# Modulated block: convolution branches, gated mix and SwiGLU feed-forward

A Trainium2 kernel in Tile, and a series of changes to it. Each change is traced through the code, then its result is given.

The kernel keeps features on the partitions and handles 1024 tokens as two 512-column halves. Most weight products are done as the seven products "1265734" on 2×2 blocks; they accumulate in PSUM banks x, y and z, which VectorE and ScalarE evacuate. Units in plan load weight blocks into raw tiles and split them into wh and wl, up to AHEAD = 2 units before the product that uses them. Row sums of squares are built by vector adds and accumulating DMAs, then summed over partitions by a matmul with ones. Tile derives the semaphores from tile accesses and gives slots per tag, while `tc.issue_after` adds issue order on one engine.

## The inputs

The reference program's inputs, by name, type and shape:

~~~text
x: float32 [1, 1024, 1024]
c: float32 [1, 1024]
w_ada: float32 [1, 1024, 6144]
b_ada: float32 [1, 6144]
norm_mix_g: float32 [1, 1024]
w_in: float32 [1, 1024, 7168]
conv_short_w: float32 [1, 3, 1024]
w_short_out: float32 [1, 1024, 1024]
conv_conf_w: float32 [1, 31, 1024]
conv_conf_b: float32 [1, 1024]
conf_ln_g: float32 [1, 1024]
conf_ln_b: float32 [1, 1024]
w_conf_out: float32 [1, 1024, 1024]
w_o: float32 [1, 1024, 1024]
norm_ffn_g: float32 [1, 1024]
w_ffn_in: float32 [1, 1024, 5632]
w_ffn_out: float32 [1, 2816, 1024]
final_norm_g: float32 [1024]
~~~

## The kernel

This version passes the check below. Parts that the changes do not touch are left out, as marked.

~~~python
from contextlib import ExitStack, contextmanager
import numpy as np
import concourse.bass as bass
import concourse.tile as tile
from concourse import mybir
from concourse._compat import with_exitstack
F32 = mybir.dt.float32
F32R = mybir.dt.float32r
AF = mybir.ActivationFunctionType
ALU = mybir.AluOpType
P = 128
D = 1024
T = 1024
H = 512
KC = D // P
DFF = 2816
FC = DFF // P
SK = 3
CK = 31
EPS = 1e-6
LN_EPS = 1e-5
V_GMIX, V_GFFN, V_GFIN, V_LNG, V_LNB, V_CB = (8 * i for i in range(6))
V_SW = 48
V_CW = V_SW + SK * KC
V_ADA = V_CW + CK * KC
NV = V_ADA + 48
ADA_ORDER = [b for k in range(KC) for b in (8 + k, k)] + list(range(16, 48))
LEAD = 7
GATES = 3
BEGUN = 2
WHOLE = 3
CLOCK = (10, 3, (5,), 9, 4)
KEPT = 3
SECOND = [*range(KC - KEPT, KC), *range(KC - KEPT)]
SQ_PARTS = (4, 2, 2)
X1_AT = 5
SUM_AT = (X1_AT + 1, 1)
AHEAD = 2
NORM_2_AT = (1, "5")
NORM_2_ROWS = {(1, "5"): (0, 1, 2, 3), (0, "3"): (4,), (1, "3"): (5, 6, 7)}
PAIRS = [
# ... lines 42 to 44 left out
GATED = 10
CONV_FROM, CONV_DUALS = 1.0, 11.06
OD_EARLY = 0.2
NORM_AT = (1, 2)
RSTD_AT = 3
LAG = 2
APART = 3
POOL_LAST = (1, 4, 7)
PRODUCTS = "1265734"
CONF_ORDER = [(d, m) for m in "1256" for d in range(2)] + [(0, "3"), (0, "7"), (0, "4"), (1, "7"), (1, "4"), (1, "3")]
MIX_ORDER = [(d, m) for m in "1267453" for d in range(2)]
MOD_FROM = 16
SUM_LAG, PITCH = 3, 16
COPY_AT = lambda n, d: n % 2 == 0
ADD_AT = lambda n, d: n < 20 or d >= 10
MOD_LATE, MOD_YA, MOD_MIX = (30, 40), range(1, 11), range(4, 10)
GROUPS = 3, 4, 4
FIRST = [sum(GROUPS[:g]) for g in range(len(GROUPS))]
PIECES = [(0, 512), (512, 256), (768, 256)]
LAST_PRODUCTS = "12674"
FILL = 120
@with_exitstack
def block_kernel(ctx: ExitStack, tc: tile.TileContext, x0, xT, c, vecs, ada, w_first, w_plain, w_duals,
                 w_short, w_conf, w_o, w_fi, w_fo0, w_fo1, outT):
    nc = tc.nc
    def pool(name, bufs, **kw):
        return ctx.enter_context(tc.tile_pool(name=name, bufs=bufs, **kw))
    def open_pool(name, bufs, stack=None, **kw):
        p = tc.tile_pool(name=name, bufs=bufs, reuse_waits="tile", **kw)
        return p, (stack.enter_context(p) if stack else p.__enter__())
    def close(*pools):
        for p, _ in reversed(pools):
            p.__exit__(None, None, None)
# ... lines 78 to 90 left out
    def ps_tile(name):
        return psp.tile([P, H], F32, tag="ps", name=name)
    def ps2_tile(name):
        return ps2p.tile([P, H], F32, tag="ps2", name=name)
    def hl_tile(name, dt=F32R):
        return tp.tile([P, H], dt, tag="t", name=name)
    def s_tile(name, dt=F32):
        return hl_tile(name, dt)
    def g_tile(name):
        return gsp.tile([P, H], F32, tag="gs", name=name)
    def f32(t):
        return t.bitcast(F32)
    halves = (slice(0, H), slice(H, T))
    nc.gpsimd.memset(fill.tile([P, FILL], F32, name="fill"), 0.0)
    vec = cp.tile([P, NV], F32, name="vec")
    cs = cp.tile([P, D], F32, name="cs")
    ones = cp.tile([P, P], F32, name="ones")
    nc.vector.memset(ones, 1.0)
    ones_c = cp.tile([P, P], F32R, name="ones_c")
    nc.gpsimd.memset(f32(ones_c), 1.0)
    eps1 = cp.tile([P, 1], F32, name="eps1")
    nc.vector.memset(eps1, EPS)
    eps2 = cp.tile([P, 1], F32, name="eps2")
    nc.vector.memset(eps2, LN_EPS)
    mod = cp.tile([P, 48], F32, name="mod")
    naff1 = cp.tile([P, KC], F32, name="naff1")
    aff2 = cp.tile([P, KC], F32, name="aff2")
    ng = cp.tile([P, V_LNG], F32, name="ng")
    wsum = cp.tile([P, CK // 2 * KC], F32, name="wsum")
    def col(base, k):
        return vec[:, base + k : base + k + 1]
    def modc(i):
        return mod[:, i : i + 1]
    raws = [rawp] * 2 + [rawbp] * 2 + [rawp]
    def raw_tile(n=1024, home=None):
        if home is None:
            raws.append(raws.pop(0))
        return (home or raws[-1]).tile([P, 1024], F32, tag="raw", name="raw")[:, :n]
# ... lines 129 to 135 left out
    def weights(src, n=1024, after=(), lo_engine=nc.vector):
        return split_w(load(src, n), n, after, lo_engine)
    def split_w(raw, n, after=(), lo_engine=nc.vector):
        wh = whp.tile([P, 1024], F32R, tag="wh", name="wh")[:, :n]
        wl = wlp.tile([P, 1024], F32R, tag="wl", name="wl")[:, :n]
# ... lines 141 to 149 left out
    def dual_units(mats, n, early=0, eng=nc.vector):
        a = {}
        def get(*blocks):
            for b in blocks:
                a[b] = load(mats[("11", "12", "21", "22").index(b)], n)
        def sums(which, after=None):
            if "1" in which:
                a["s1"] = a["22"] if early == 2 else raw_tile(n)
                dual_units.home = raws[-1]
                eng.tensor_tensor(a["s1"], a["21"], a["22"], ALU.add)
            with tc.issue_after(after) if after else ExitStack():
                if "3" in which:
                    eng.tensor_tensor(a["21"], a["21"], a["11"], ALU.add)
                if "2" in which:
                    dual_units.ins = eng.tensor_tensor(a["11"], a["11"], a["s1"], ALU.add).ins
        def begin():
            a["s2"] = s2p.tile([P, T], F32, tag="x1", name="s2")[:, :n]
            with tc.issue_after(load.ins):
                nc.sync.dma_start(a["s2"], mats[0])
            yield
            for b in (2, 3):
                nc.gpsimd.dma_start(a["s2"], mats[b], accum_op=ALU.add)
            yield
        def unit_begun(m):
            get(*{"1": ("11",), "2": ("12",), "5": ("21", "22"), "7": ("11", "12"), "4": ("22",)}.get(m, ()))
            if m == "5":
                sums("1")
            elif m == "7":
                sums("3")
                eng.tensor_tensor(a["12"], a["12"], a["s2"], ALU.add)
            return split_w(a[{"1": "11", "2": "12", "6": "s2", "5": "s1", "7": "21", "3": "12", "4": "22"}[m]], n, (), eng)
        def unit(m, after=None):
            if "s2" in a:
                return unit_begun(m)
            if early == 2:
                get(*{"1": ("11",), "2": ("12",), "6": ("21", "22", "11"), "3": ("12",), "4": ("22",)}.get(m, ()))
            elif early:
                get(*{"1": ("11",), "2": ("12", "21", "22", "11")}.get(m, ()))
            elif m == "1":
                get("11", "12", "21", "22")
            if m in "12":
                w = split_w(a["1" + m], n, (), eng)
                if eng is nc.gpsimd:
                    sums("13" if m == "1" else "2")
                return w
            if m == "6" and eng is not nc.gpsimd:
                sums("132", after)
            if m == "3":
                eng.tensor_tensor(a["12"], a["12"], a["11"], ALU.add)
            return split_w(a[{"6": "11", "5": "s1", "7": "21", "3": "12", "4": "22"}[m]], n, (), eng)
        return {m: (lambda *after, m=m: unit(m, *after)) for m in PRODUCTS} | {"begin": begin()}
    def apart_units(mats, eng, on_eng=PRODUCTS, after=None):
        a = {}
        def add(out, x, y):
            unit.eng.tensor_tensor(out, x, y, ALU.add)
            return out
        def get(b):
            return load(mats[("11", "12", "21", "22").index(b)])
# ... lines 208 to 280 left out
    class Summed:
        def __init__(self, name, mats):
            self.a = dict(zip(("11", "12", "21", "22"), mats))
            self.s = {m: dram.tile([P, T + PITCH], F32, name=f"{name}_{m}")[:, :T] for m in "6573"}
        def copy(self, m):
            nc.sync.dma_start(self.s[m], self.a[{"5": "22", "7": "11", "6": "11", "3": "12"}[m]])
# ... lines 287 to 308 left out
    def units_of(n, d, after=None):
        return {m: (lambda m=m: summed[n, d].unit(m, (split.act, split.ins) if after and m not in after else ())) for m in PRODUCTS}
# ... lines 311 to 353 left out
    def next_w():
        fetch(ahead[0] + 1)
        return ready.pop(0)
# ... lines 357 to 372 left out
    def affine(dst, k, sc, gains, g):
        nc.vector.scalar_tensor_tensor(
            out=dst[:, k : k + 1], in0=modc(sc + k), scalar=1.0, in1=gains[:, g + k : g + k + 1],
            op0=ALU.add, op1=ALU.mult,
        )
# ... lines 378 to 388 left out
    def col_block(w, act, hs, name, ks):
# ... lines 390 to 392 left out
        return outs
    def product(banks, m, t, evac=None, between=None, y_tile=ps2_tile, z_tile=ps_tile, onto="", by_k=False):
        w = next_w()
        b = {"1": "x", "6": "x", "7": "x", "4": "x", "2": "y", "5": "z", "3": "z"}[m]
        n = len(t)
        if by_k:
            for k in range(n):
                for p in range(2):
                    c0 = (p * n + k) * P
                    mm3([banks[b, p]], slice(c0, c0 + P), w, [t[k]], m not in onto and k == 0, k == n - 1, m in onto)
            for p in range(2):
                evac(p, m, banks[b, p])
            return
        for p in range(2):
            if (b, p) not in banks:
                banks[b, p] = {"x": ps_tile, "y": y_tile, "z": z_tile}[b](b)
            ps = banks[b, p]
            for k in range(n):
                c0 = (p * n + k) * P
                mm3([ps], slice(c0, c0 + P), w, [t[k]], m in "125" and m not in onto and k == 0, k == n - 1, m in "6734" + onto)
            if evac:
                evac(p, m, ps)
            if between and p == 0:
                between()
# ... lines 417 to 425 left out
    def t_pair(name):
        return hl_tile(name + "h"), hl_tile(name + "l")
    def t_split(src, hi, lo, negative=False):
        if negative:
            t_split.act = nc.scalar.activation(hi, src, AF.Copy, scale=-1.0).ins
            t_split.ins = minus(lo, src, f32(hi))
            return
        t_split.act = nc.scalar.copy(hi, src).ins
        t_split.ins = nc.vector.tensor_tensor(lo, src, f32(hi), ALU.subtract).ins
    def minus(out, a, b):
        return nc.vector.scalar_tensor_tensor(out=out, in0=a, scalar=-1.0, in1=b, op0=ALU.mult, op1=ALU.subtract).ins
    def onto(a, b):
        return nc.gpsimd.dma_start(a, b, accum_op=ALU.add).ins
    def rstd_start(ss, eps, name, n=H, tile_of=g_tile):
# ... lines 440 to 443 left out
    def rstd_end(ss, eps, r, t, exp):
        nc.vector.scalar_tensor_tensor(out=t, in0=r, scalar=-0.5, in1=r, op0=ALU.mult, op1=ALU.mult)
        nc.vector.scalar_tensor_tensor(out=t, in0=ss, scalar=eps, in1=t, op0=ALU.add, op1=ALU.mult)
        rstd_end.ins = nc.vector.scalar_tensor_tensor(out=r, in0=t, scalar=1.5, in1=r, op0=ALU.add, op1=ALU.mult).ins
        return r
# ... lines 449 to 457 left out
    def load_rsqrt(ins):
        with tc.issue_after(ins):
            act = nc.scalar.activation(cp.tile([P, 1], F32, name="rs"), ones[:, :1], AF.Abs_reciprocal_sqrt)
        load_rsqrt.ins = act.ins
# ... lines 462 to 480 left out
    def first_operands(act, n=2):
        return [(second_w(i), act(i)) for i in range(n)]
# ... lines 483 to 525 left out
    def parts_sum(out, hl):
        for t in hl:
            nc.tensor.matmul(out, ones_c, t, start=t is hl[0], stop=t is hl[-1])
    def norm_start(acc, name, n=H, tile_of=g_tile, ss_tile=ps_tile):
        ss = ss_tile("ss")
        acc = acc if isinstance(acc, list) else [acc]
        for t in acc:
            norm_start.ins = nc.tensor.matmul(ss[:, :n], ones, t, start=t is acc[0], stop=t is acc[-1]).ins
        return rstd_start(ss, eps1, name, n, tile_of)
    u = []
    gate_dram = {(b, j): dram.tile([P, T], F32, name=f"gate_{b}{j}") for b in "ab" for j in range(KC)}
    def uc_tile(name, n=T + CK - 1, dt=F32):
        return ucp.tile([P, T + CK - 1], dt, tag="uc", name=name)[:, :n]
# ... lines 539 to 554 left out
    crow = diffp.tile([P, T + CK - 1], F32, tag="diff", name="diff")[:1, :D]
# ... lines 556 to 561 left out
    nc.scalar.activation(cp.tile([P, 1], F32, name="si"), ones[:, :1], AF.Silu)
# ... lines 563 to 616 left out
    def act_x(k, h=0):
        nonlocal rx_0, rx_1
        if h == 0:
            with ExitStack() as after:
# ... lines 621 to 624 left out
                for i in range(2 * k, 2 * k + 2):
                    modulation(i, ucp.tile([P, T + CK - 1], F32, tag="uc", name="ada")[:, :D])
# ... lines 627 to 662 left out
    KH = KC // 2
    sc = [None] * KC
    q_dram = {}
    def q_store(j):
        q_dram[j] = dram.tile([P, T], F32, name=f"q{j}")
        nc.sync.dma_start(q_dram[j], sc[j])
# ... lines 669 to 679 left out
    def plus(out, ps, b):
        plus.ins = nc.vector.tensor_tensor(out, ps, b, ALU.add).ins
    def times(out, a, b):
        plus.ins = nc.vector.tensor_tensor(out, a, b, ALU.mult).ins
    def minus_times(out, a, b):
        plus.ins = nc.vector.scalar_tensor_tensor(out=out, in0=a, scalar=-1.0, in1=b, op0=ALU.mult, op1=ALU.mult).ins
# ... lines 686 to 708 left out
        def bring(i):
            nc.scalar.copy(banks["x", i], st[i]["c"][0])
        def evac(i, m, ps):
            plus.ins = None
            read(i, m, ps)
            if plus.ins:
                late_by = 2 * max(0, d - GATED + 1)
                reads.append((d + (2 * (PRODUCTS.index(m) - late_by) + i + 1) / (2 * len(PRODUCTS)), plus.ins))
# ... lines 717 to 772 left out
    m1 = diffp.tile([P, T + CK - 1], F32, tag="diff", name="m1")
# ... lines 774 to 779 left out
    def part_stores():
        while held:
            d, p, t = held.pop(0)
            part_dram[d, p] = dram.tile([P, H], F32, name=f"part{d}{p}")
# ... lines 784 to 792 left out
    def gate_of(d, p, ps):
        gate(*PAIRS[2 * d + p][1], 0, ps)
# ... lines 795 to 814 left out
    def acts(n):
        for _ in range(n):
            act_x(order_1.pop(0), 1)
# ... lines 818 to 900 left out
    cv_dram = [dram.tile([P, T], F32, name=f"cv{j}") for j in range(KC)]
    NE = (T + CK - 1) // 2
    TAPS = CK // 2 * 3
    def conv_at(j):
        return CONV_FROM + j * CONV_DUALS / KC
    def lo_at(t):
        at = 5 * (t - 1) if t < BEGUN + 1 else 5 * BEGUN + 7 * (t - BEGUN - 1)
        return pool_los[min(int(at) + 5, len(pool_los) - 1)]
    def read_at(t):
        return max((r for r in reads if r[0] <= t), key=lambda r: r[0])[1]
    def copy_at(t):
        return max((r for r in copies if r[0] <= max(t, copies[0][0])), key=lambda r: r[0])[1]
    def conv(j):
        eo = u[j].rearrange("p (n two) -> p n two", two=2)
        ev, od = eo[:, :, 0], eo[:, :, 1]
        diff = diffp.tile([P, T + CK - 1], F32, tag="diff", name="diff")
# ... lines 917 to 933 left out
        def both(s):
            return col(V_CW + 2 * s * KC, j) if s == CK // 2 else wsum[:, s * KC + j : s * KC + j + 1]
# ... lines 936 to 960 left out
    def ln_mean():
        mu = []
        for h in range(2):
            mps = ps2_tile("mu")
            nc.tensor.matmul(mps, ones, tot[h], start=True, stop=True)
            mu.append(hl_tile(f"mu{h}", dt=F32))
            nc.scalar.activation(mu[h], mps, AF.Copy, scale=1.0 / D)
        return mu
    sqs = [None, None]
    def ln_square(j):
# ... lines 971 to 973 left out
        for h in range(2):
            with tc.issue_after(split_w.lo):
                nc.vector.tensor_tensor(cv[j][:, halves[h]], cv[j][:, halves[h]], mu[h], ALU.subtract)
            sq = g_tile("sq")
            nc.scalar.activation(sq, cv[j][:, halves[h]], AF.Square, scale=1.0 / 32.0)
            if j == 0:
                sqs[h] = sq
            else:
                nc.vector.tensor_tensor(sqs[h], sqs[h], sq, ALU.add)
    def ln_rstd(sqs):
        rs = []
        for h, hl in enumerate([parts(t) for t in sqs]):
            var = ps2_tile("var")
            with tc.issue_after(mm3.ins):
# ... lines 988 to 990 left out
    win_banks.append({(b, p): ring[i][p] for b, i in (("x", 2), ("y", 1), ("z", 0)) for p in range(2)})
    win_banks += [{(b, p): ring[(d + i) % 3][p] for i, b in enumerate("xyz") for p in range(2)}
                  for d in range(BEGUN + 1, GATED)]
    win_banks += [{(b, p): ring[i][p] for b, i in (("x", (d + 1 - GATED) % 2), ("z", 2)) for p in range(2)}
# ... lines 995 to 997 left out
    for d, m in win_order:
        if (d, m) == (n_duals - 2, PRODUCTS[-2]):
            q_steps.pop(0)()
        if d + 1 >= GATED and d + 1 < n_duals:
            if m == PRODUCTS[-3]:
# ... lines 1003 to 1006 left out
        if d + 1 < BEGUN and m == PRODUCTS[-1]:
            for p in range(2):
                nc.scalar.copy(win_banks[d + 1]["x", p], m1[2 * (d + 1) + p])
        with tc.issue_after(mm3.ins) if (d, m) == (0, "6") else ExitStack():
            if BEGUN < d < GATED and m == "1":
                ahead[0] = AHEAD
            product(win_banks[d], m, th[m], win_evacs[d], onto="2")
            ahead[0] = AHEAD
            if BEGUN < d < GATED and m == "1":
# ... lines 1016 to 1020 left out
        if (d, m) == (0, PRODUCTS[-1]):
            for h in range(2):
                tot.append(hl_tile(f"tot{h}", dt=F32))
                nc.gpsimd.memset(tot[h], 0.0)
        if win_order.index((d, m)) >= len(win_order) - 7:
            q_steps.pop(0)()
        with tc.issue_after(load.ins), tc.issue_after(split_w.lo):
            sums_step(win_order.index((d, m)), d)
        if m == "5":
            for n in range(2 * (BEGUN < d < GATED)):
                with tc.issue_after(short_conv.ins):
                    modulation_of(MOD_FROM + n_mod, load(ada[MOD_FROM + n_mod], home=dual_units.home))
                n_mod += 1
    assert not to_add
    while late:
        late.pop(0)()
    later, whole = list(range(*MOD_LATE)), []
    def late_modulation(behind, more, tile_of):
        if whole:
            with tc.issue_after(behind):
                modulation_of(*whole.pop())
        if more and later:
            whole.append((later.pop(0), tile_of()))
            with tc.issue_after(load.ins):
                nc.sync.dma_start(whole[0][1], ada[whole[0][0]])
    tz = {m: [None] * KH for m in PRODUCTS}
    t2z = [None] * KH
    def z_of(k, h):
        return cv[k][:, halves[h]]
# ... lines 1050 to 1053 left out
    def z_split(m, k, src, negative=False):
        tz[m][k] = split(src, hl_tile, "z" + m, negative)
    def z_first(k):
        act_b(k, 0)
        z_split("12"[k // KH], k % KH, z_of(k, 0))
# ... lines 1059 to 1062 left out
    def z_6(k):
        act_b(k + KH, 1)
        t2z[k] = hl_tile("t2z", F32)
        minus(t2z[k], z_of(k, 0), z_of(k + KH, 1))
        z_split("6", k, t2z[k])
    def z_7(k):
        nc.vector.tensor_tensor(z_of(k, 1), z_of(k + KH, 1), z_of(k, 1), ALU.subtract)
        z_split("7", k, z_of(k, 1))
    def z_4(k):
        minus(z_of(k + KH, 0), t2z[k], z_of(k + KH, 0))
        z_split("4", k, z_of(k + KH, 0))
# ... lines 1074 to 1083 left out
        def evac(i, m, ps):
            if m == "1":
                if d == 1:
                    banks["y", i] = ps2_tile("y")
                nc.scalar.copy(banks["y", i], ps)
            elif m in "65":
                st[m, i] = s_tile("vz")
                nc.scalar.copy(st[m, i], ps)
            elif m == "2":
                with tc.issue_after(split_w.lo):
                    out(i, 0, 0, times, ps)
            elif m == "7":
                z = ps2_tile("z")
                plus(z, ps, st["5", i])
                out(i, 1, 1, minus_times, z)
            elif m == "3":
                plus(ps, ps, st["6", i])
                out(i, 0, 1, times, ps)
            else:
                out(i, 1, 0, minus_times, ps)
        return evac
    def gates_a(d, m):
        row, h = {"2": (0, 0), "7": (1, 1), "3": (0, 1), "4": (1, 0)}.get(m, (0, None))
        for i in range(2 * (h is not None)):
            j = 4 * d + 2 * i + row
            ma[j, h] = s_tile(f"ma{j}{h}")
            (nc.scalar if m == "2" else nc.sync).dma_start(ma[j, h], gate_dram["a", j][:, halves[h]])
    ya_banks = [{(bank, p): ring[(1 + n) % 3][p] for bank, n in (("x", 2 * d), ("y", 1), ("z", 1)) for p in range(2)}
                for d in range(2)]
    ya_evacs = [ya_evac(d, banks) for d, banks in enumerate(ya_banks)]
    for i, (d, m) in enumerate(ya_order):
        gates_a(d, m)
        product(ya_banks[d], m, tq[m], ya_evacs[d], onto="2")
        if q_steps:
            q_steps.pop(0)()
        if i in MOD_YA:
            late_modulation(
                split_w.lo, i % 2, lambda: diffp.tile([P, T + CK - 1], F32, tag="diff", name="ada")[:, :T]
# ... lines 1122 to 1129 left out
        elif i > KC + 2:
            z_first(i - KC - 2)
    tm = {m: [None] * KH for m in PRODUCTS}
    t2m = [None] * KH
    def tm_split(m, k, src, negative=False):
        tm[m][k] = split(src, hl_tile, "mg" + m, negative)
    def yb_evac(d, banks):
        st = {}
        def out(i, row, h, op, src):
            j = 4 * d + 2 * i + row
            g = gbs.pop((j, h))
            op(g, src, g)
            by_dma = d == 0 and (row, h) != (1, 0) or (row, h) == (0, 0)
            if not by_dma:
                nc.vector.tensor_tensor(ma[j, h], ma[j, h], g, ALU.add)
            if (row, h) == (1, 0):
                tm_split("12"[d], j % KH, ma[j, h])
            elif by_dma:
                nc.gpsimd.dma_start(ma[j, h], g, accum_op=ALU.add)
        def evac(i, m, ps):
            if m == "1":
                nc.scalar.copy(banks["y", i], ps)
            elif m in "65":
                st[m, i] = s_tile("vz")
                nc.scalar.copy(st[m, i], ps)
            elif m == "2":
                out(i, 0, 0, times, ps)
            elif m == "7":
                plus(st["5", i], ps, st["5", i])
                out(i, 1, 1, minus_times, st["5", i])
            elif m == "3":
                plus(st["6", i], ps, st["6", i])
                out(i, 0, 1, times, st["6", i])
            else:
                out(i, 1, 0, minus_times, ps)
        return evac
    gbs = {}
    def gates_b(d, m):
        row, h = {"2": (0, 0), "7": (1, 1), "3": (0, 1), "4": (1, 0)}.get(m, (0, None))
        for i in range(2 * (h is not None)):
            j = 4 * d + 2 * i + row
            gbs[j, h] = g_tile("gb")
            with tc.issue_after(conf_adds[-1]) if conf_adds else ExitStack():
                nc.gpsimd.dma_start(gbs[j, h], gate_dram["b", j][:, halves[h]])
    yb_banks = [{} for _ in range(2)]
    for p in range(2):
        yb_banks[0].update({("x", p): ring[1][p], ("y", p): ring[0][p], ("z", p): ring[0][p]})
        yb_banks[1]["x", p] = ring[2][p]
    yb_evacs = [yb_evac(d, banks) for d, banks in enumerate(yb_banks)]
    def each(f, *ks):
        return lambda: [f(k) for k in ks]
    def z_3(k):
        z_split("3", k, z_of(k + KH, 1))
# ... lines 1183 to 1189 left out
    for d, m in yb_order:
# ... lines 1191 to 1193 left out
        gates_b(d, m)
        product(yb_banks[d], m, tz[m], yb_evacs[d], onto="2", by_k=m in "12")
        z_steps.get((d, m), lambda: None)()
    x1 = [None] * KC
    x1_dram = [dram.tile([P, T], F32, name=f"x1_dram{j}") for j in range(KC)]
    sums, xrs = {}, {}
    def xr_loads(d, m):
        row, h = {"2": (0, 0), "6": (0, 1), "7": (1, 1), "4": (1, 0)}.get(m, (0, None))
        for i in range(2 * (h is not None)):
            j = 4 * d + 2 * i + row
            xrs[j, h] = g_tile("xr")
            nc.sync.dma_start(xrs[j, h], xT[j, :, halves[h]])
    def x1_done(j, h, sq, ins):
        dst = x1[j][:, halves[h]]
        nc.gpsimd.dma_start(x1_dram[j][:, halves[h]], dst)
        mix.sq = nc.scalar.activation(sq, dst, AF.Square, scale=1.0 / 32.0).ins
        if h not in sums:
            sums[h] = sq
        elif h and j % 2:
            if j < KC - 1:
                mix.add = onto(sums[h], sq)
            else:
                sums["odd"], sums[h] = sums[h], sq
        elif h:
            mix.add = nc.vector.tensor_tensor(sums[h], sums[h], sq, ALU.add).ins
            if j == 2:
                nc.vector.tensor_tensor(sums[h], sums[h], sums.pop("odd"), ALU.add)
        else:
            mix.add = nc.vector.tensor_tensor(sums[h], sums[h], sq, ALU.add).ins
        mix.half_0 = ins
    def mix_evac(d, banks):
        def evac(i, m, ps):
            if m == "1":
                nc.scalar.copy(banks["y", i], ps)
                return
            row, h = {"2": (0, 0), "6": (0, 1), "3": (0, 1), "7": (1, 1), "5": (1, 1), "4": (1, 0)}[m]
            j = 4 * d + 2 * i + row
            if x1[j] is None:
                x1[j] = ucp.tile([P, T + CK - 1], F32, tag="uc", name=f"x1{j}")[:, :T]
            dst = x1[j][:, halves[h]]
            src = dst if m in "53" else xrs.pop((j, h))
            ins = nc.vector.scalar_tensor_tensor(
                out=dst, in0=ps, scalar=ngm[:, j : j + 1] if row else modc(16 + j), in1=src, op0=ALU.mult, op1=ALU.add
            ).ins
            if m in "24":
                x1_done(j, h, src, ins)
            elif m in "53":
                x1_done(j, h, g_tile("sq"), ins)
        return evac
    def mix():
        banks = [{} for _ in range(2)]
        for p in range(2):
            banks[0]["x", p] = ring[0][p]
            banks[0]["y", p] = banks[0]["z", p] = ps2_tile("y")
            banks[1].update({("x", p): ring[1][p], ("y", p): ring[2][p], ("z", p): ring[2][p]})
        evacs = [mix_evac(d, b) for d, b in enumerate(banks)]
        b = {(r, c): [ma[4 * r + k, c] for k in range(KH)] for r in range(2) for c in range(2)}
        def m_6(k):
            nc.vector.tensor_tensor(b[0, 1][k], b[0, 0][k], b[0, 1][k], ALU.subtract)
            t2m[k] = hl_tile("t2m", F32)
            minus(t2m[k], b[0, 1][k], b[1, 1][k])
            for r in range(2):
                onto(b[r, 0][k], t2m[k])
            tm_split("6", k, t2m[k])
        def m_7(k):
            tm_split("7", k, b[0, 0][k], True)
        def m_4(k):
            tm_split("4", k, b[1, 0][k], True)
        steps = {
            (0, "2"): each(m_6, 0, 1), (1, "2"): each(m_6, 2, 3), (0, "6"): each(m_7, *range(KH)),
            (1, "6"): each(m_4, *range(KH)), (0, "7"): lambda: [tm_split("5", k, b[0, 1][k]) for k in range(KH)],
            (0, "4"): lambda: [tm_split("3", k, b[1, 1][k]) for k in range(KH)],
        }
        for i, (d, m) in enumerate(MIX_ORDER):
            for step in MIX_ORDER[i + 1 : i + 2]:
                xr_loads(*step)
            if i in MOD_MIX:
                late_modulation(split.ins, i + 1 in MOD_MIX, lambda: s2p.tile([P, T], F32, tag="x1", name="ada"))
            if i == MOD_MIX[-1]:
                for k in range(KC):
                    affine(aff2, k, 32, vec, V_GFFN)
            product(banks[d], m, tm[m], evacs[d], norm_2_first if (d, m) == NORM_2_AT else None, onto="2")
            if (d, m) in NORM_2_ROWS:
                norm_2_rows(NORM_2_ROWS[d, m])
            if (d, m) == MIX_ORDER[-1]:
                load_rsqrt(mix.sq)
            steps.get((d, m), lambda: None)()
    shift_2 = []
    def h2_of(k, h, r2, hi_lo=None):
        t = x1[k][:, halves[h]]
        h2_of.scaled = nc.vector.scalar_tensor_tensor(
            out=t, in0=t, scalar=aff2[:, k : k + 1], in1=r2, op0=ALU.mult, op1=ALU.mult
        ).ins
        if hi_lo:
            hi, lo = hi_lo
            h2_of.hi = nc.scalar.activation(hi, t, AF.Identity, bias=modc(24 + k)).ins
            h2_of.lo = nc.vector.scalar_tensor_tensor(
                out=lo, in0=t, scalar=modc(24 + k), in1=f32(hi), op0=ALU.add, op1=ALU.subtract
            ).ins
# ... lines 1293 to 1296 left out
    ts = {m: [None] * (KC // 2) for m in PRODUCTS}
    def norm_2_first():
        ss, hl = ring[1][0], parts(sums[0])
        load_rsqrt(parts.ins)
        with tc.issue_after(mm3.ins):
            parts_sum(ss, hl)
        r2_0.append(rstd_end(*rstd_start(ss, eps1, "r2")))
    r2_0 = []
    def norm_2_rows(ks):
        for k in ks:
            ts["12"[k // KH]][k % KH] = hl = t_pair(f"h2{k}")
            h2_of(k, 0, r2_0[0], hl)
    t2 = []
    def norm_2_half(k, r2):
        h2_of(k, 1, r2)
        b22 = h2_of(k + KH, 1, r2)
        b11, b12 = (x1[k][:, s] for s in halves)
        norm_2_half.scaled.append(h2_of.scaled)
        nc.vector.tensor_tensor(b12, b11, b12, ALU.subtract)
        t2.append(hl_tile("t2", dt=F32))
        minus(t2[k], b12, b22)
        for i in (k, k + KH):
            onto(x1[i][:, halves[0]], t2[k])
        ts["6"][k] = t_pair("t2")
        t_split(t2[k], *ts["6"][k])
    norm_2_half.scaled = []
    def norm_2_sums(m):
        with tc.issue_after(t_split.ins), tc.issue_after(t_split.act):
            for k in range(KH):
                ts[m][k] = t_pair("t" + m)
                row, h = {"5": (k, 1), "7": (k, 0), "3": (k + KH, 1), "4": (k + KH, 0)}[m]
                t_split(x1[row][:, halves[h]], *ts[m][k], negative=m in "74")
        norm_2_sums.ins = t_split.ins
    N_IN = FC // 2
    EARLY = [2, 2, 1] + [0] * (N_IN - 3)
    in_units = [units_of("in", d, "-") if d < 2 else dual_units([w_fi[d, m] for m in range(4)], 1024, EARLY[d]) for d in range(N_IN)]
    close(phase_1.pop())
    s2p = open_pool("s2", 1, side="right", stack=ctx)[1]
    in_order = [(0, "1"), (1, "1"), (0, "2"), (2, "1"), (1, "2")] + [(d, m) for d in range(2) for m in PRODUCTS[2:]]
    in_order += [(d, m) for d in range(2, N_IN) for m in PRODUCTS if (d, m) != (2, "1")]
    def in_unit(d, m):
        if (d, m) in ((0, "7"), (0, "3"), (0, "4"), (1, "6")):
            with tc.issue_after(t_split.ins), tc.issue_after(t_split.act):
                return in_units[d][m]()
        if d == 1 and m in PRODUCTS[3:]:
            with tc.issue_after(norm_2_sums.ins):
                return in_units[d][m]()
        if (d, m) == (1, "2"):
            with tc.issue_after(rstd_end.ins):
                return in_units[d][m]()
        if (d, m) == (0, "6"):
            with tc.issue_after(mix.add):
                return in_units[d][m]()
        return in_units[d][m]()
    plan += [lambda d=d, m=m: in_unit(d, m) for d, m in in_order]
    h2_of.lo = None
    ngm = cp.tile([P, KC], F32, name="ngm")
    nc.vector.tensor_scalar(ngm, mod[:, 16:24], -1.0, None, ALU.mult)
    mix()
    assert not later and not whole
    raws[:] = [rawp] * 3 + [rawbp] * 2
    ha = {}
    in_banks = [{} for _ in range(N_IN)]
    def in_tile(d, m):
        if m == "1" or (m == "6" if d == 0 else m == "5" and d > 1):
            return g_tile("g" + m)
        return hl_tile("g" + m, dt=F32) if d == 0 else gip.tile([P, H], F32, tag="g", name="g" + m)
    first_4 = []
    @contextmanager
    def behind(d, *what):
        with ExitStack() as order:
            if d == 0:
                for ins in what:
                    order.enter_context(tc.issue_after(ins))
            yield
    def in_evac(d):
        def evac(p, m, ps):
            f = 2 * d + p
            if m in "165":
                ha[f, m] = t = in_tile(d, m)
                nc.scalar.copy(t, ps)
            elif m == "2":
                with behind(d, norm_2_half.scaled[p]):
                    nc.vector.tensor_tensor(ha[f, "1"], ps, ha[f, "1"], ALU.add)
            elif m == "7":
                t = ha[f, "5"]
                with behind(d, t_split.ins):
                    nc.vector.tensor_tensor(t, ps, t, ALU.add)
                nc.scalar.activation(t, t, AF.Silu, scale=-1.0)
            elif m == "3":
                t = ha[f, "6"]
                with behind(d, t_split.ins):
                    nc.vector.tensor_tensor(t, ps, t, ALU.add)
                if d == 0:
                    first_4[:] = split_w.hi, split_w.lo
                with behind(d, split_w.lo):
                    nc.vector.tensor_tensor(t, t, ha[f, "5"], ALU.mult)
            else:
                t = gip.tile([P, H], F32, tag="g", name="g4")
                with behind(d, *first_4):
                    nc.scalar.activation(t, ps, AF.Silu, scale=-1.0)
                    in_evac.ins = nc.vector.tensor_tensor(t, t, ha[f, "1"], ALU.mult).ins
                ha[f, "4"] = t
        return evac
    hid_dram = {}
    def store(key, src):
        hid_dram[key] = dram.tile([P, T], F32R, name="hid" + "_".join(map(str, key)))
        if key[0] == N_IN - 1:
            hl = t_pair("hid")
            t_split(src, *hl)
            for t, s in zip(hl, halves):
                nc.gpsimd.dma_start(hid_dram[key][:, s], t)
            return
        s = stagep.tile([P, T], F32R, tag="stage", name="stage")
        t_split(src, s[:, :H], s[:, H:])
        nc.gpsimd.dma_start(hid_dram[key], s)
    def hid_set(d):
        (b11, b12), (b21, b22) = ((ha[2 * d + p, "4"], ha[2 * d + p, "6"]) for p in range(2))
        store((d, "1"), b11)
        store((d, "2"), b21)
        yield
        t2 = gip.tile([P, H], F32, tag="g", name="t2")
# ... lines 1419 to 1429 left out
    def t_load(key):
        hl = t_pair("t")
        for t, s in zip(hl, halves):
            nc.gpsimd.dma_start(t, hid_dram[key][:, s])
        return hl
    to = {}
    def group_load(g, m):
        to[g, m] = [t_load((FIRST[g] + i, m)) for i in range(GROUPS[g])]
    def in_product(d, m, between=None):
        late = EARLY[d] == 1
        if late and m == "2":
            for p in range(2):
                in_evac(d)(p, "1", in_banks[d]["x", p])
        product(in_banks[d], m, ts[m], None if late and m == "1" else in_evac(d), between,
                z_tile=ps2_tile if d in (0, 2) else ps_tile)
        if d == N_IN - 1:
            group_load(0, m)
    ss = ps_tile("ss")
    r2 = None
    def norm_2_start():
        nonlocal r2
        r2 = norm_start(sums[1], "r2", ss_tile=lambda name: ss)
    in_product(0, "1")
    in_product(1, "1", norm_2_start)
    for t, k in shift_2:
        with tc.issue_after(r2[4]):
            nc.scalar.activation(t, t, AF.Identity, bias=modc(24 + k))
    r2 = rstd_end(*r2)
    norm_2_half(0, r2)
    for i, (d, m) in enumerate(in_order[2:5]):
        norm_2_half(i + 1, r2)
        in_product(d, m)
    for i, (d, m) in enumerate(in_order[5:]):
        if i < 4:
            norm_2_sums("5734"[i])
        elif i == 4:
            close(*phase_1)
            rawap = open_pool("raw_a", 1, side="right", stack=ctx)[1]
            raws.append(rawap)
            x1aps = [s2p, open_pool("x1a", 1, side="right", stack=ctx)[1]]
            phase_2 = [open_pool("gi", 7), open_pool("stage", 3, side="right")]
            gip, stagep = (p for _, p in phase_2)
        with ExitStack() as order:
            if d < 2:
                order.enter_context(tc.issue_after(mm3.ins))
            in_product(d, m)
        if m == PRODUCTS[-1]:
            if 2 <= d < 6:
                with tc.issue_after(in_evac.ins):
                    for b in range(40 + 2 * (d - 2), 42 + 2 * (d - 2)):
                        modulation(b, x1aps[b % 2].tile([P, T], F32, tag="x1", name="ada"))
            last_set = hid_set(d)
            if 1 < d < N_IN - 1:
                list(last_set)
            elif d:
                next(last_set)
            if d == N_IN - 2:
                close(phase_2.pop())
                x1bp = open_pool("x1b", 3, side="right", stack=ctx)[1]
                x1 = {j: (x1aps[j] if j < 2 else x1bp).tile([P, T], F32, tag="x1", name=f"x1{j}") for j in (0, 1, 4, 5, 2)}
                for j in x1:
                    nc.gpsimd.dma_start(x1[j], x1_dram[j])
        elif (d, m) == (1, "6"):
            list(hid_set(0))
        elif d == 2:
            next(last_set, None)
    ng2 = cp.tile([P, KC], F32, name="ng2")
    nc.vector.tensor_scalar(ng2, mod[:, 40:48], -1.0, None, ALU.mult)
    def last_loads():
        close(*phase_2)
        x1cp = open_pool("x1c", 3, stack=ctx)[1]
        for j in (3, 6, 7):
            x1[j] = x1cp.tile([P, T], F32, tag="x1", name=f"x1{j}")
            nc.gpsimd.dma_start(x1[j], x1_dram[j])
    def out_evac(d):
        def evac(p, m, ps):
            low = m in "574"
            j = 2 * d + p + 4 * low
            dst = x1[j][:, halves[m in "6537"]]
            nc.vector.scalar_tensor_tensor(
                out=dst, in0=ps, scalar=ng2[:, j : j + 1] if low else modc(40 + j), in1=dst, op0=ALU.mult, op1=ALU.add
            )
        return evac
    def last_units(mats, first):
        a, homes = {}, dict(zip(("11", "12", "21", "22"), (rawp, rawbp, rawp, rawp) if first else (rawap, rawp, rawp, rawp)))
        def add(out, x, y):
            nc.vector.tensor_tensor(out, x, y, ALU.add)
        def unit(m):
            if m == "1":
                for i, (b, home) in enumerate(homes.items()):
                    a[b] = load(mats[i], home=home)
            if m == "6":
                if not first:
                    split_5()
                a["s1"] = raw_tile(home=rawbp)
# ... lines 1525 to 1537 left out
    FINAL = len(GROUPS) - 1
# ... lines 1539 to 1547 left out
    for g in range(FINAL):
        for d in range(2):
            banks = {}
            for m in PRODUCTS:
                product(banks, m, to[g, m], out_evac(d))
                if (g, d) == (0, 0) and m in "126":
                    next(last_set, None)
# ... lines 1555 to 1559 left out
    LAST = len(PIECES) - 1
    def wide_tile(name):
        return hl_tile(name, dt=F32)
    def on_pool(i, j):
        return i < LAST or j in POOL_LAST
    def piece_done(i, j):
        nonlocal norm, acc
        at, n = PIECES[i]
        dst = x1[j][:, at : at + n]
        sq = wide_tile("sq")[:, :n]
        act = nc.scalar.activation(sq, dst, AF.Square, scale=1.0 / 32.0)
        sqs.append(sq)
        c = len(sqs) - 1
        if i == LAST and c == KC - 1:
# ... lines 1574 to 1588 left out
    def last_evac(d, i):
        at, n = PIECES[i]
        def evac(p, m, ps):
            low = m in "574"
            j = 2 * d + p + 4 * low
            dst = x1[j][:, slice(at, at + n) if i else halves[m in "67"]]
            last_evac.ins = nc.vector.scalar_tensor_tensor(
                out=dst, in0=ps, scalar=ng2[:, j : j + 1] if low else modc(40 + j), in1=dst, op0=ALU.mult, op1=ALU.add
            ).ins
            if m in "2453":
                piece_done(i, j)
# ... lines 1600 to 1613 left out
    def piece_sum(i, j):
        with tc.issue_after(last_evac.ins):
            nc.vector.tensor_tensor(sqs[0], sqs[0], sqs[j], ALU.add)
    def piece_scale(i, rf):
# ... lines 1618 to 1624 left out
        for j in range(0, KC, m):
            ys = wide_tile("y") if m > 1 else x1[j][:, at : at + n]
            ys = ys.rearrange("p (m n) -> p m n", n=n)
            for d in range(m):
                y, src = ys[:, d], x1[j + d][:, at : at + n]
                if on_pool(i, j + d):
                    nc.gpsimd.tensor_tensor(y, src, rp, ALU.mult)
# ... lines 1632 to 1652 left out
    for d in range(2):
        banks = {}
        for m in LAST_PRODUCTS:
            product(banks, m, to[FINAL, m], last_evac(d, 0))
    ws = {}
    for i in range(1, len(PIECES)):
# ... lines 1659 to 1665 left out
def _chunks(v):
    return v.reshape(-1, P).T
def _cols(w, blocks):
    w = w.reshape(KC, P, -1, P).transpose(2, 1, 0, 3)
    return np.ascontiguousarray(w[blocks]).reshape(len(blocks), P, KC * P)
# ... lines 1671 to 1677 left out
def kernel(**inputs):
# ... lines 1679 to 1696 left out
    def out_duals(g):
        ks = [range(2 * FIRST[g] + n, 2 * (FIRST[g] + GROUPS[g]), 2) for n in range(2)]
        return _duals(w_fo, [range(4), range(4, 8)], ks)
    arrays = {
# ... lines 1701 to 1706 left out
        "w_plain": _cols(w_in, gated[GATES : GATES + 1]),
        "w_duals": _duals(w_in, list(zip(*pairs)), [range(KC // 2), range(KC // 2, KC)]),
        "w_short": _duals(i["w_short_out"][0], [j[::2], j[1::2]], [range(KC // 2), range(KC // 2, KC)]),
        "w_conf": _duals(i["w_conf_out"][0], [j[::2], j[1::2]], [range(KC // 2), range(KC // 2, KC)]),
# ... lines 1711 to 1717 left out
    for name, a in arrays.items():
        feeds[f"in_{name}"] = np.ascontiguousarray(a)
        args.append(nc.dram_tensor(f"in_{name}", a.shape, F32, kind="ExternalInput").ap())
    args.append(nc.dram_tensor("outT", (KC, P, T), F32, kind="ExternalOutput").ap())
# ... lines 1722 to 1727 left out
~~~

## The check

Each version is built for the chip and then run in the instruction-level simulator with its race detector on. The run must end, and the outputs must be finite and agree with the reference within bounds. A version can fail by a data race (a PSUM bank conflict among them), a semaphore race, a deadlock, NaN or inf, wrong values, a read of memory that it has not written, or a refusal by the build. The simulator fills memory that was never written with NaN and refuses most reads of bytes that still belong to an earlier tile. Tile gives a tile its slot at its first write; tiles of one tag take their slots in the order in which the code first writes them, while other ready work may be reordered; a deadlock over slots is found when the kernel is built.

## Change 1, to the kernel above

~~~diff
--- before.py
+++ after.py
@@ -1328,12 +1328,12 @@
                 t_split(x1[row][:, halves[h]], *ts[m][k], negative=m in "74")
         norm_2_sums.ins = t_split.ins
     N_IN = FC // 2
-    EARLY = [2, 2, 1] + [0] * (N_IN - 3)
+    EARLY = [2, 2, 2] + [0] * (N_IN - 3)
     in_units = [units_of("in", d, "-") if d < 2 else dual_units([w_fi[d, m] for m in range(4)], 1024, EARLY[d]) for d in range(N_IN)]
     close(phase_1.pop())
     s2p = open_pool("s2", 1, side="right", stack=ctx)[1]
-    in_order = [(0, "1"), (1, "1"), (0, "2"), (2, "1"), (1, "2")] + [(d, m) for d in range(2) for m in PRODUCTS[2:]]
-    in_order += [(d, m) for d in range(2, N_IN) for m in PRODUCTS if (d, m) != (2, "1")]
+    in_order = [(0, "1"), (1, "1"), (0, "2"), (2, "1"), (1, "2"), (2, "2")] + [(d, m) for d in range(2) for m in PRODUCTS[2:]]
+    in_order += [(d, m) for d in range(2, N_IN) for m in PRODUCTS if (d, m) not in in_order[:6]]
     def in_unit(d, m):
         if (d, m) in ((0, "7"), (0, "3"), (0, "4"), (1, "6")):
             with tc.issue_after(t_split.ins), tc.issue_after(t_split.act):
@@ -1357,7 +1357,12 @@
     raws[:] = [rawp] * 3 + [rawbp] * 2
     ha = {}
     in_banks = [{} for _ in range(N_IN)]
-    def in_tile(d, m):
+    held_1 = []
+    def in_tile(d, m, p):
+        if (d, m) == (2, "1"):
+            if not held_1:
+                held_1.append(s2p.tile([P, T], F32, tag="x1", name="g1"))
+            return held_1[0][:, halves[p]]
         if m == "1" or (m == "6" if d == 0 else m == "5" and d > 1):
             return g_tile("g" + m)
         return hl_tile("g" + m, dt=F32) if d == 0 else gip.tile([P, H], F32, tag="g", name="g" + m)
@@ -1373,7 +1378,7 @@
         def evac(p, m, ps):
             f = 2 * d + p
             if m in "165":
-                ha[f, m] = t = in_tile(d, m)
+                ha[f, m] = t = in_tile(d, m, p)
                 nc.scalar.copy(t, ps)
             elif m == "2":
                 with behind(d, norm_2_half.scaled[p]):
@@ -1459,7 +1464,8 @@
     for i, (d, m) in enumerate(in_order[2:5]):
         norm_2_half(i + 1, r2)
         in_product(d, m)
-    for i, (d, m) in enumerate(in_order[5:]):
+    in_product(*in_order[5])
+    for i, (d, m) in enumerate(in_order[6:]):
         if i < 4:
             norm_2_sums("5734"[i])
         elif i == 4:
~~~

The change sets EARLY[2] to 2, moves product (2, "2") ahead of (0, "6"), and copies the (2, "1") result into held_1, a tile of s2p. Two things are to be checked: whether held_1 keeps s2p's single x1 slot from its first write through the (2, "4") evac without blocking other users, and whether hid_set(1) runs to its end with one fewer next(last_set, None).

`s2p = open_pool("s2", 1, side="right", stack=ctx)[1]` has one x1 slot. mix() uses it for five ada tiles, at i = 4 to 8, and `assert not later and not whole` shows that each was passed to modulation_of before held_1 exists. The copies of (2, "1") write its two 512-column halves, the (2, "2") evac adds into them in place, and the (2, "4") evac reads `ha[f, "1"]` last. The next s2p tile, ada for b = 40, is made after in_product(2, "4"), so everything that held_1 makes its write wait for is emitted earlier. With EARLY[2] at 2, units "1" and "2" keep no raw tile: "6" loads 21, 22 and 11 afresh and "3" loads 12.

hid_set(1) gets one next at (1, "4") and one each at (2, "6"), "5", "7" and "3": five. hid_set(10) gets one at (10, "4") and three under `m in "126"`: four, and to[FINAL, m] needs all seven of its keys. Five therefore carry the same generator past its last store, long before group_load(0, m) runs at d = 10.

Verdict: it passes the check.

Result: the version passed the check.

## Change 2, on top of change 1

~~~diff
--- before.py
+++ after.py
@@ -1328,7 +1328,7 @@
                 t_split(x1[row][:, halves[h]], *ts[m][k], negative=m in "74")
         norm_2_sums.ins = t_split.ins
     N_IN = FC // 2
-    EARLY = [2, 2, 2] + [0] * (N_IN - 3)
+    EARLY = [2, 2, 1] + [0] * (N_IN - 3)
     in_units = [units_of("in", d, "-") if d < 2 else dual_units([w_fi[d, m] for m in range(4)], 1024, EARLY[d]) for d in range(N_IN)]
     close(phase_1.pop())
     s2p = open_pool("s2", 1, side="right", stack=ctx)[1]
~~~

The change returns EARLY[2] to 1 while product (2, "2") stays ahead of (0, "6"). Two things are to be checked: whether the x banks of (2, "1") stay intact until in_product copies them into held_1 at (2, "2"), and whether the raw slots holding blocks 21, 22 and 11 from unit (2, "2") until unit (2, "6") leave enough for the loads between.

With EARLY[2] at 1, `late` gives product (2, "1") no evac, and in_product(2, "2") first copies `in_banks[d]["x", p]`. Only (1, "2") lies between, and it writes the y banks of d = 1. The x banks of d = 2 are next written by (2, "6"), so the copy reads them intact.

raws holds one entry per slot, as the one-buffer rawap shows: three rawp, two rawbp. Units run two ahead, so after the list is set (0, "2"), (2, "1") and (1, "2") draw the three rawp entries. Unit (2, "2") then draws 12 and 21 from rawbp, 22 and 11 from rawp. (0, "6") draws the third rawp slot, and (0, "5") draws rawbp, where 0 of 2 are free.

Block 21 is released by the split of (2, "7"), block 12 by that of (2, "3"). Those splits write wh and wl tiles that stand behind the ones of (0, "5"), and one tag is first written in code order. The wh tile of (0, "5") needs the raw tile that is waiting, so the circle is closed. held_1 keeps the s2p slot too, since (2, "4") is never reached.

Verdict: it deadlocks.

Result: the version deadlocked.

~~~text
DeadlockException: Deadlock detected!
Tile raw_6982 (needed by I-6983, InstDMACopy from kernel.py::132) is waiting for a slot of tag 'raw' (without tag= or offset=, a tile's tag is its name) of pool 'raw_b' (bufs=2); all of that tag's slots are held by raw_6894, raw_6896.
Tile ada_7694 (needed by I-7695, InstDMACopy from kernel.py::365) is waiting for a slot of tag 'x1' of pool 's2' (bufs=1); all of that tag's slots are held by g1_6979.
Tile raw_7134 (needed by I-7135, InstDMACopy from kernel.py::132) is waiting for a slot of tag 'raw' (without tag= or offset=, a tile's tag is its name) of pool 'raw' (bufs=3); all of that tag's slots are held by raw_6898, raw_6900, raw_7082.
If the tiles on a line above must be live at the same time, raise bufs= for their tag or give some of them another tag.
[cut]
~~~

## Change 3, on top of change 1

~~~diff
--- before.py
+++ after.py
@@ -1455,16 +1455,17 @@
         nonlocal r2
         r2 = norm_start(sums[1], "r2", ss_tile=lambda name: ss)
     in_product(0, "1")
-    in_product(1, "1", norm_2_start)
+    in_product(1, "1")
+    norm_2_start()
     for t, k in shift_2:
         with tc.issue_after(r2[4]):
             nc.scalar.activation(t, t, AF.Identity, bias=modc(24 + k))
     r2 = rstd_end(*r2)
     norm_2_half(0, r2)
-    for i, (d, m) in enumerate(in_order[2:5]):
-        norm_2_half(i + 1, r2)
+    for k, (d, m) in zip((1, None, 2, 3), in_order[2:6]):
+        if k:
+            norm_2_half(k, r2)
         in_product(d, m)
-    in_product(*in_order[5])
     for i, (d, m) in enumerate(in_order[6:]):
         if i < 4:
             norm_2_sums("5734"[i])
~~~

The change calls norm_2_start after all of product (1, "1") and spreads norm_2_half(1) to norm_2_half(3) over the next four products, with none directly before (2, "1"). Two things are to be checked: whether ss gets a ps slot when first written after both (1, "1") x banks, and whether norm_2_half.scaled and ts["6"] are filled before the (0, "2") evac and product (0, "6") use them.

The ps tiles are now first written in the order x and x of (0, "1"), x and x of (1, "1"), then ss, which makes it fifth. The x banks of d = 0, 1 and 2 are all live between (2, "1") and (0, "4"), so the tag serves six tiles in the version it starts from. The banks of mix() are released by reads emitted earlier, none of which needs ss. After the first x bank of (2, "1") the second can take the slot of ss: rstd_end reads `in0=ss` for the last time, is emitted before that product and depends on none of its banks. r2 is also assigned before `r2[4]` is used.

The zip pairs 1 with (0, "2"), None with (2, "1"), 2 with (1, "2") and 3 with (2, "2"). Calls 0 and 1 have appended two entries to norm_2_half.scaled when the (0, "2") evac indexes scaled[0] and scaled[1]. The calls stay in the order 0 to 3, so `t2[k]` matches each append, and all four entries of ts["6"] exist when (0, "6") starts at in_order[6].

Verdict: it passes the check.

Result: the version passed the check.

## Change 4, to the kernel above

~~~diff
--- before.py
+++ after.py
@@ -1144,7 +1144,7 @@
                 nc.vector.tensor_tensor(ma[j, h], ma[j, h], g, ALU.add)
             if (row, h) == (1, 0):
                 tm_split("12"[d], j % KH, ma[j, h])
-            elif by_dma:
+            elif d == 0:
                 nc.gpsimd.dma_start(ma[j, h], g, accum_op=ALU.add)
         def evac(i, m, ps):
             if m == "1":
@@ -1210,14 +1210,10 @@
         if h not in sums:
             sums[h] = sq
         elif h and j % 2:
-            if j < KC - 1:
-                mix.add = onto(sums[h], sq)
-            else:
-                sums["odd"], sums[h] = sums[h], sq
+            mix.add = onto(sums[h], sq)
         elif h:
-            mix.add = nc.vector.tensor_tensor(sums[h], sums[h], sq, ALU.add).ins
-            if j == 2:
-                nc.vector.tensor_tensor(sums[h], sums[h], sums.pop("odd"), ALU.add)
+            with tc.issue_after(h2_of.lo) if h2_of.lo else ExitStack():
+                mix.add = nc.vector.tensor_tensor(sums[h], sums[h], sq, ALU.add).ins
         else:
             mix.add = nc.vector.tensor_tensor(sums[h], sums[h], sq, ALU.add).ins
         mix.half_0 = ins
~~~

The change makes yb_evac's accumulating DMA depend on d == 0 instead of by_dma, adds all odd half-1 squares after the first by DMA in x1_done, and orders the even adds after h2_of.lo. Two things are to be checked: whether every g in yb_evac is added exactly once to ma[j, h] for each d, row and h, and whether sums[1] holds all eight squares when norm_2_start reads it.

`by_dma = d == 0 and (row, h) != (1, 0) or (row, h) == (0, 0)` is also true for d = 1 at (0, 0). At d = 0 the three cases other than (1, 0) skip the vector add and take the DMA, and (1, 0) takes the vector add: one addition each. At d = 1, (0, 1), (1, 1) and (1, 0) take the vector add. At d = 1 and (0, 0), `if not by_dma` skips the vector add and `elif d == 0` skips the DMA: no addition. Product "2" calls this case for i = 0 and 1, so j = 4 and 6. `gbs.pop((j, h))` has removed g, and nothing else reads it, so the gated conformer term is lost from ma[4, 0] and ma[6, 0].

For half 1, j = 1 starts sums[1]; 3, 5 and 7 join by DMA, and 0, 2, 4 and 6 by vector add. All are on one tile, so Tile orders them, and norm_2_start reads eight squares.

The loss stays in the data: mix() uses ma[4, 0] and ma[6, 0] as b[1, 0][0] and b[1, 0][2]. They hold finite values without that term, so the block's output is numerically wrong.

Verdict: it gives wrong values.

Result: the version gave wrong values.

~~~text
output 0 (1, 1024, 1024): relative error 2.878e-01 (under 2e-2 is asked for); farthest at (0, 357, 24): -0.9880657196044922 for 3.188516855239868
~~~
